# A change to a kernel

A Trainium2 kernel in raw Bass. Each change is traced through the code before it is run; then its result is given, and at the end why.

## The inputs

From the reference program:

~~~python
D_MODEL = 1024
BATCH = 1
SEQ = 2048
DEPTH = 1
DEC_BATCH = 8
DEC_SEQ = 16
PAST_LEN = 128
CHUNK = 64
D_MIX = D_MODEL
D_A = D_MIX // 2
D_B = D_MIX - D_A
N_GROUPS_A = 4
GROUP_DIM_A = D_A // N_GROUPS_A
GMLP_CHUNK = 128
N_HEADS_B = 8
HEAD_DIM_B = D_B // N_HEADS_B
LEFT_CHUNKS = 8
BAND = (LEFT_CHUNKS + 1) * CHUNK
MAX_REL = 128
N_REL = 2 * MAX_REL + 1
D_IN = 3 * D_A + 4 * D_B
ALPHA = (2 * DEPTH) ** 0.25
BETA = (8 * DEPTH) ** -0.25
LN_EPS = 1e-5
kernel_name = "hybrid_gmlp_bandattn_stream_step"
_drawn_inputs = setup_inputs
def setup_inputs(seed: int = 0) -> dict:
    key = jax.random.key(seed)
    ks = jax.random.split(key, 13)
    kv_past = min(LEFT_CHUNKS * CHUNK, PAST_LEN)
    def nrm(k, shape):
        return jax.random.normal(k, shape, jnp.float32)
    return {
        'x_prompt': nrm(ks[0], (BATCH, SEQ, D_MODEL)),
        'x_sample': nrm(ks[1], (DEC_BATCH, DEC_SEQ, D_MODEL)),
        'cache_k': nrm(ks[2], (DEPTH, DEC_BATCH, kv_past, N_HEADS_B, HEAD_DIM_B)),
        'cache_v': nrm(ks[3], (DEPTH, DEC_BATCH, kv_past, N_HEADS_B, HEAD_DIM_B)),
        'w_in': nrm(ks[4], (DEPTH, D_MODEL, D_IN)) * (D_MODEL ** -0.5),
        'w_sgu': nrm(ks[5], (DEPTH, N_GROUPS_A, GMLP_CHUNK, GMLP_CHUNK)) * (GMLP_CHUNK ** -0.5),
        'b_sgu': 1.0 + 0.1 * nrm(ks[6], (DEPTH, N_GROUPS_A, GMLP_CHUNK)),
        'ln_v_g': 1.0 + 0.1 * nrm(ks[7], (DEPTH, D_A)),
        'ln_v_b': 0.02 * nrm(ks[8], (DEPTH, D_A)),
        'rel_bias': 0.2 * nrm(ks[9], (DEPTH, N_HEADS_B, N_REL)),
        'w_out': nrm(ks[10], (DEPTH, D_MIX, D_MODEL)) * (D_MIX ** -0.5 * BETA),
        'ln_g': 1.0 + 0.1 * nrm(ks[11], (DEPTH, D_MODEL)),
        'ln_b': 0.02 * nrm(ks[12], (DEPTH, D_MODEL)),
    }
def setup_inputs(seed=0):
    import zlib
    import numpy as np
    out = dict(_drawn_inputs(seed))
    spreads = {}
    factors = {'b_sgu': 4.051, 'ln_v_b': 2.957, 'rel_bias': 8.0, 'ln_b': 2.906}
    for name, (base, spread) in spreads.items():
        noise = np.random.default_rng([zlib.crc32(name.encode()), seed]).standard_normal(out[name].shape)
        drawn = base * np.exp(spread * noise) if base else spread * noise
        out[name] = __import__('jax').numpy.asarray(drawn.astype(out[name].dtype))
    for name, factor in factors.items():
        out[name] = (out[name] * factor).astype(out[name].dtype)
    return out
~~~

## The kernel

This version passes the check below. Parts that the changes do not touch are left out, as marked.

~~~python
import numpy as np
import concourse.bass as bass
from concourse import mybir
from contextlib import ExitStack
P = 128
D = 1024
KC = D // P
HK = KC // 2
SEQ = 2048
SB, SN = 8, 16
T = SEQ + SB * SN
TILES = T // P
PTILES = SEQ // P
GRP = 4
HD = 64
HEADS = 8
PAST = 128
SKEYS = PAST + SN
WIN = 640
CLIP = 128
REL = 6 * P
KEEP = 512
NEAR = 320
ALPHA = 2.0 ** 0.25
EPS = 1e-5
QSCALE = -(HD ** -0.5)
MASKED = 3.0e38
KR = 6
TAIL = 4
IDLE_PRODUCTS = 8
HALF_S = SB * SN // 2
ORDER = np.concatenate([np.arange(0, 1536), np.arange(SEQ, SEQ + HALF_S), np.arange(1536, SEQ),
                        np.arange(SEQ + HALF_S, T)])
PASSES = 2
WIDTH = [512, 576]
SPLIT = [1, 2]
BLOCK_AT = [(0, 512), (1024, 1600)]
BLOCK_TILE = [(0, 4), (8, 12)]
PAIRS = [("u", 0), ("za", 0), ("u", 2), ("za", 2), ("k", 0), ("k", 2), ("q", 0), ("q", 2), ("z", 0), ("z", 2)]
NP = len(PAIRS)
OPS = 7
ALL_PAIRS = PASSES * NP
SUM_OF = [0, 2, 0, 1, 0, 3, 2]
FINAL = [(0, 0), (1, 1), (1, 0), (0, 1)]
COPY_OF = [0, 2, 2, 1]
KO = [0, 1, 2, 3, 4, 5, 7, 6]
V_MID = 8
V_EARLY = 13
LAG = 4
def tile_seq(kind, t):
    return t if kind == "va" else TILES + 1 + t
def events():
    out = [("va", t) for t in range(TILES)]
    out += [("f", m, p) for m in range(NP) for p in range(OPS)]
    out += [("v", t) for t in range(V_MID)]
    out += [("f", m, p) for m in range(NP, ALL_PAIRS) for p in range(OPS)]
    return out + [("v", t) for t in range(V_MID, TILES)]
EVENTS = events()
DONE = {event: n + 1 for n, event in enumerate(EVENTS)}
def pair_of(m):
    return m // NP, PAIRS[m % NP][0], PAIRS[m % NP][1]
def unit_of(n):
    pas, kind, g0 = pair_of(n // 4)
    dg, tb = FINAL[n % 4]
    return pas, kind, g0 + dg, tb
NUNITS = 4 * ALL_PAIRS
def counted(kinds):
    out = {}
    for n in range(NUNITS):
        if unit_of(n)[1] in kinds:
            out[n] = len(out) + 1
    return out
U_COUNT = counted(("u",))
ZA_COUNT = counted(("za",))
HANDED = counted(("z", "za", "q", "k"))
U_UNITS = list(U_COUNT)
def stores():
    place, count, turn = {}, [0] * 4, 0
    def staged(event, slots, each):
        place[event] = [(s, count[s]) for s in slots]
        for s in slots:
            count[s] += each
# ... lines 83 to 98 left out
STAGED, STORES = stores()
def k_tail_stores():
    out, count = {}, [0, 0]
    for n in range(NUNITS):
        pas, kind, _, tb = unit_of(n)
        if pas and kind == "k":
            count[n % 2] += 1 + tb
            out[n] = count[n % 2]
    return out, count
KT_AFTER, KT_ALL = k_tail_stores()
def step_builds(step):
    m, p = divmod(step, OPS)
    pas = m // NP
    first, last = pas * NP * OPS, (pas + 1) * NP * OPS
    out = []
    if step - first in FIRST_IN:
        out += [("op", pas * NP, FIRST_IN[step - first])]
    b, p_b = divmod(step - LAG, OPS)
    if step - LAG >= first and b + 1 < (pas + 1) * NP:
        out.append(("op", b + 1, p_b))
    return out + [("piece", pas + 1, j) for j in PIECES_IN.get(last - step, ())]
FIRST_IN = {0: 3, 1: 6}
FIRST_EARLY = [0, 1, 2, 4, 5]
PIECES_IN = {4: (0,), 3: (1,), 2: (2,), 1: (3, 4)}
PIECES_AFTER = [5, 7, 6]
def builds():
    out = [("piece", 0, j) for j in KO]
    for pas in range(PASSES):
        out += [("op", pas * NP, p) for p in FIRST_EARLY]
        for step in range(pas * NP * OPS, (pas + 1) * NP * OPS):
            out += step_builds(step)
        out += [("piece", pas + 1, j) for j in PIECES_AFTER]
    return {what: n + 1 for n, what in enumerate(out)}
BUILT = builds()
X_FIRST = [(kc, p) for kc in range(HK) for p in range(4)]
X_REST = [(kc, p) for p in range(4, OPS) for kc in range(HK)]
X_IN_TILE = [{}, {}]
# ... lines 136 to 138 left out
X_IN_STEP = {step: X_REST[3 * step:3 * step + 3] for step in range(4)}
def x_pieces(pas, kc, p):
    return pas * HK * OPS + (X_FIRST + X_REST).index((kc, p)) + 1
XT_ORDER = [("va", 0, 0), ("va", 1, 0), ("va", 0, 1), ("va", 1, 1)]
XT_ORDER += [("va", t, h) for t in range(2, TILES) for h in range(2)]
XT_ORDER += [("v", t, h) for t in range(TILES) for h in range(2)]
XT_COUNT = {half: n + 1 for n, half in enumerate(XT_ORDER)}
XT_PLACES = 7
def xt_place(kind, t, h):
    if kind == "v" and h == 0 and t in (1, V_MID + 1):
        return 6
    if tile_seq(kind, t) % 2:
        return 2 + h
    return 4 + h if kind == "v" and t > V_MID else h
TOKEN_TILES = [e for e in EVENTS if e[0] in ("va", "v")]
def xt_loads_before(kind, t, h):
    seq = tile_seq(kind, t)
    return sum(tile_seq(*e) % 2 == seq % 2 and tile_seq(*e) < seq for e in TOKEN_TILES)
def xt_user_before(kind, t, h):
    had = [e for e in TOKEN_TILES if xt_place(*e, h) == xt_place(kind, t, h) and tile_seq(*e) < tile_seq(kind, t)]
    return had[-1] if had else None
def tile_number(kind, t):
    return t + 1 + (TILES if kind == "v" else 0)
def key_tiles(t):
    return min(t, 4) + 1
UNITS = [(t, p) for t in range(PTILES) for p in range(GRP)]
NU = len(UNITS)
def turned_copies(u):
    return 3 if key_tiles(UNITS[u][0]) > 4 else 1
def before(count):
    out = [0]
    for u in range(NU):
        out.append(out[-1] + count(u))
    return out
COPIES_BEFORE = before(turned_copies)
TURNED_BEFORE = before(lambda u: 4 if key_tiles(UNITS[u][0]) > 4 else 2)
V_CYCLES = TILES - V_EARLY
CYCLES = V_CYCLES + 2 * TILES
START = [V_CYCLES + 2 * n for n in range(TILES)]
STORE = [START[n] + (3 if n < TILES - TAIL else 2) for n in range(TILES)]
X_LOAD = [V_CYCLES, V_CYCLES] + [STORE[n - 2] for n in range(2, TILES)]
POOL_TILES = TILES - TAIL
SLOTS = 4
WO_IN = {V_CYCLES - 2: [(), (0,)], V_CYCLES - 1: [(1,), (2, 3)], V_CYCLES: [(4, 5), (6, 7)]}
STREAM_IN = [V_CYCLES + 3 + 2 * b for b in range(SB)]
def at_cycle(cycle, later):
    return [b for b in range(SB) if STREAM_IN[b] + later == cycle]
def key_runs(t):
    if t == 2:
        return [(0, 1, 0), (0, 3, P)]
    if t < 4:
        return [(0, t + 1, 0)]
    first = (t - 4) % KR
    n = 2 if KR - first in (1, 2) else 3
    return [(first, n, 512 - n * P), ((first + n) % KR, 5 - n, 512)]
def score_columns(t):
    return (key_runs(t)[0][2], 512 if t == 2 else key_tiles(t) * P)
def skewed(s_skew, heads, queries, past, keys):
    first = WIN - 1 - past
    flat = s_skew.rearrange("h i m -> h (i m)")[heads, first:first + queries * REL]
    return flat.rearrange("h (i m) -> i h m", m=REL)[:, :, 0:keys]
def hybrid_stream_step(nc, x, x_t, x_tiles, w_tok, w_pair, w_o, w_sgu, b_sgu, ln_v_g, ln_v_b, ln_v_cols, rel_rev, ln_g, ln_b,
                       cache_k, cache_v, y_out, v_all, k_tail, gv_out):
    f32, f32r = mybir.dt.float32, mybir.dt.float32r
    ALU = mybir.AluOpType
    ACT = mybir.ActivationFunctionType
    ctx = ExitStack()
    with ctx:
        def dram(name, shape, dt=f32):
            return nc.dram_tensor(name, shape, dt).ap()
        def sem(name):
            return ctx.enter_context(nc.semaphore(name))
# ... lines 211 to 218 left out
        def at(name, offset, shape, dt=f32):
            return nc.alloc_sbuf_tensor_at(name, [P, *shape], dt, offset=base + offset)
# ... lines 221 to 229 left out
        copy_at = 8 * HK * WIDTH[1] * OPS
        copies = [at(f"copy{j}", copy_at + 4 * WIDTH[1] * i, [WIDTH[1]]) for j, i in enumerate((1, 0, 2))]
        s1 = at("s1", copy_at + 8192, [HK, P])
        ring_at = copy_at + 10240
# ... lines 234 to 264 left out
        slab = ctx.enter_context(nc.sbuf_tensor("slab", [P, (here + base - nc.sbuf_base) // 4], f32))
# ... lines 266 to 297 left out
        s_ps = [ctx.enter_context(nc.psum_tensor(f"s_ps{h}", [P, 1024], f32)) for h in range(2)]
        pt_both = ctx.enter_context(nc.psum_tensor("pt_ps", [P, 2, 8, HD], f32))
        oo_ps = ctx.enter_context(nc.psum_tensor("oo_ps", [P, 1024], f32))
# ... lines 301 to 338 left out
        proj_done = sem("proj_done")
        tile_evac = sem("tile_evac")
        copied = sem("copied")
        added = sem("added")
        handed = sem("handed")
        u_gelu = sem("u_gelu")
# ... lines 345 to 413 left out
        FINISHED = counted(("z", "q", "k"))
        LAST_F = DONE["f", ALL_PAIRS - 1, OPS - 1]
        def sum_at(p, pas):
            held = sums[SUM_OF[p]]
            return held[:, 0, 0:WIDTH[0]] if SPLIT[pas] == 1 else held[:, :, 0:WIDTH[pas] // 2]
        def wide(held, pas):
            held = held[:, 0:WIDTH[pas]]
            return held if SPLIT[pas] == 1 else held.rearrange("p (c j) -> p c j", c=2)
        def unit_sum(n):
            pas, kind, _, tb = unit_of(n)
            return u[FINAL[n % 4][0]][tb] if kind == "u" else cs[n % 2]
        def key_slots(rows, i, first, count):
            if first + count <= KR:
                return k[rows, first:first + count, i, :]
            held = k[rows, first, i, :]
            return bass.AP(held.tensor, held.offset, [held.ap[0], [(1 - KR) * 2 * GRP * P, 2], [1, P]])
        def slot(unit, h):
            return (2 * unit + h) % SLOTS
        def out_bank(half):
            return s_ps[0][:, 0:512] if V_CYCLES + half > NU // 2 and half % 2 else out_ps[:]
        def out_free(half):
            return half - 1 if V_CYCLES + half > NU // 2 else half
        def has_fifth(unit):
            return 0 <= unit < NU and key_tiles(UNITS[unit][0]) > 4
        def closes_tile(unit):
            return 0 <= unit < NU and UNITS[unit][1] == GRP - 1
        block = ctx.enter_context(nc.Block())
        @block.sync
        def _(sp):
            def load_xt(kind, t, h):
                had = xt_user_before(kind, t, h)
                if had:
                    if h:
                        sp.wait_ge(proj_done, DONE[had])
                    else:
                        sp.wait_ge(xt_freed, tile_number(*had))
                sp.dma_start(xt_f[xt_place(kind, t, h)][:],
                             x_tiles[t, :, HK * h:HK * h + HK, :]).then_inc(xt_loaded[tile_seq(kind, t) % 2][h], 16)
            def load_xo(a, kc):
                for p, at_k, tb in ((0, kc, 0), (4, kc, 1), (6, HK + kc, 1), (3, HK + kc, 0)):
                    t0 = BLOCK_AT[a][tb]
                    sp.dma_start(xo_f[a][p][:, kc, :], x_t[:, at_k, t0:t0 + WIDTH[a]]).then_inc(xo_loaded[a][kc], 16)
            def store_mix(t):
                sp.wait_ge(mix_copied, t + 1)
                s = STAGED["va", t][0][0]
                held = st[s][:, 0:512].rearrange("p (g t) -> p g t", g=GRP)
                if t < PTILES:
                    t0 = t * P + (HALF_S if t >= 12 else 0)
                    sp.dma_start(s_mix[:, :, t0:t0 + P].rearrange("g c t -> c g t"), held).then_inc(st_stored[s], 16)
                else:
                    for tb in range(2):
                        t0 = BLOCK_AT[1][tb] + KEEP
                        sp.dma_start(s_mix[:, :, t0:t0 + HALF_S].rearrange("g c t -> c g t"),
                                     held[:, :, tb * HALF_S:(tb + 1) * HALF_S]).then_inc(st_stored[s], 16)
            def load_mixb(j):
                pas, _, g, tb = unit_of(U_UNITS[j])
                t0 = BLOCK_AT[pas][tb]
                sp.dma_start(mixb[j % 2][:, 0:WIDTH[pas]], s_mix[g, :, t0:t0 + WIDTH[pas]]).then_inc(mixb_loaded[j % 2], 16)
# ... lines 472 to 495 left out
            def mixb_after(n):
                if n in U_COUNT:
                    j = U_COUNT[n] - 1
                    if j + 2 < len(U_UNITS) and j + 2 not in (8, 9):
                        sp.wait_ge(u_mixed, j + 1)
                        load_mixb(j + 2)
            def store_v(t):
                s = STAGED["v", t][0][0]
                sp.wait_ge(tile_evac, tile_number("v", t))
                sp.dma_start(v_all[t * P:t * P + P, :], st[s][:, 0:512]).then_inc(st_stored[s], 16)
            def load_qk(t):
                sp.dma_start(q[t % 2][:].bitcast(f32), s_q[t].rearrange("c a g j -> c (a g) j")).then_inc(qk_loaded[t % 2], 16)
                sp.dma_start(k[:, t % KR].bitcast(f32), s_k[t].rearrange("c a g j -> c (a g) j")).then_inc(qk_loaded[t % 2], 16)
            def load_v(t):
                s, before = STAGED["v", t][0]
                sp.wait_ge(st_stored[s], 16 * (before + 1))
                sp.dma_start(v[t % KR][:], v_all[t * P:t * P + P, :]).then_inc(v_loaded[t % 2], 16)
            def load_z(t):
                sp.dma_start(z[t % 2][:], s_z[t]).then_inc(z_loaded[t % 2], 16)
            def load_y(n):
                if n >= 2:
                    sp.wait_ge(out_done, 2 * n - 2)
                sp.dma_start(yr[n % 2][:, 0:GRP, :], s_y[n]).then_inc(y_loaded[n % 2], 16)
            def load_x(n):
                if n >= 2:
                    sp.wait_ge(r_stored[n % 2], 16 * (n // 2))
                sp.dma_start(r[n % 2][:], x[n * P:n * P + P, :]).then_inc(r_loaded[n % 2], 16)
            def load_wo(j):
                h, k0 = j // 4, 2 * (j % 4)
                sp.dma_start(wo_raw[h][:, k0:k0 + 2, :], w_o[h, :, k0:k0 + 2, :]).then_inc(wo_loaded[j], 16)
            def load_keys(b):
                sp.dma_start(kt[:, :, 0:PAST], cache_k[b, :, :, :]).then_inc(k_loaded, 16)
            def load_values(b):
                sp.dma_start(vc[:], cache_v[b, :, :]).then_inc(vs_loaded, 16)
                sp.dma_start(vnew[0:SN, :], v_all[SEQ + b * SN:SEQ + b * SN + SN, :]).then_inc(vs_loaded, 16)
# ... lines 531 to 567 left out
            for pas in range(PASSES):
                for m in range(NP * pas, NP * pas + NP):
                    for p in range(OPS):
# ... lines 571 to 585 left out
                        if m == NP * pas + NP - 1 and p == 0:
# ... lines 587 to 591 left out
                            load_xt("v", t + 1, 0)
                sp.wait_ge(added, 4 * NP * (pas + 1) - 1)
                load_xt("v", V_MID * pas + 1, 1)
                store_unit(4 * NP * (pas + 1) - 1)
                if pas == 0:
                    sp.wait_ge(added, 4 * NP)
                    for t in range(V_MID):
                        if t < HK:
# ... lines 600 to 716 left out
        def _(pool):
# ... lines 718 to 729 left out
            def sum_x(a, j):
                kc, i = divmod(j, 4)
                out, first, second = ((1, 4, 0), (2, 6, 1), (4, 6, 4), (5, 3, 2))[i]
                done = 16 * a + j
                if i == 0:
                    pool.wait_ge(xo_loaded[a][kc], 64)
                if done:
                    pool.wait_ge(x_summed, done)
                nc.gpsimd.tensor_tensor(xo_f[a][out][:, kc, :], xo_f[a][first][:, kc, :], xo_f[a][second][:, kc, :],
                                        ALU.subtract).then_inc(x_summed, 1)
# ... lines 740 to 760 left out
            def gate_u(n):
                if n not in U_COUNT:
                    return
                pas, _, _, tb = unit_of(n)
                j = U_COUNT[n] - 1
                held = unit_sum(n)[:, 0:WIDTH[pas]]
                pool.wait_ge(mix_scaled, j + 1)
                pool.wait_ge(u_gelu, j + 1)
                nc.gpsimd.tensor_tensor(held, held, mixb[j % 2][:, 0:WIDTH[pas]], ALU.mult).then_inc(u_mixed, 1)
# ... lines 770 to 829 left out
        def _(act):
            def load_piece(stage, j):
                act.dma_start(wp_raw[:, j, 1, :], w_tok[min(stage, 1), :, j, :]).then_inc(piece_loaded[j], 16)
            def load_block(m, j):
                act.dma_start(blocks[j][:], w_pair[m % NP, j, :, :, :]).then_inc(block_loaded[j], 16)
            def w_high_part(what):
                if what[0] == "piece":
                    _, stage, j = what
                    act.wait_ge(piece_loaded[j], 16 * (stage + 1))
                    nc.scalar.activation(wp[:, j, 0, :], wp_raw[:, j, 1, :], ACT.Copy).then_inc(w_high, 1)
                    return
                _, m, p = what
# ... lines 842 to 847 left out
                if p in (0, 3, 5):
                    act.wait_ge(block_loaded[{0: 0, 3: 1, 5: 3}[p]], 16 * (m + 1))
                else:
                    act.wait_ge(w_summed, 4 * m + {1: 1, 2: 2, 4: 3, 6: 4}[p])
                nc.scalar.activation(wf[:, p, 0], operand[p][:], ACT.Copy).then_inc(w_high, 1)
            def xt_high_part(kind, t, h):
                b = xt_place(kind, t, h)
                act.wait_ge(xt_loaded[tile_seq(kind, t) % 2][h], 16 * (xt_loads_before(kind, t, h) + 1))
                nc.scalar.activation(xt_h[b][:], xt_f[b][:], ACT.Copy).then_inc(xt_high, 1)
            def xo_high_part(a, kc, p):
                if p in (0, 3, 6):
                    act.wait_ge(xo_loaded[a][kc], 64)
                else:
                    act.wait_ge(x_summed, 16 * a + 4 * kc + {1: 1, 2: 2, 4: 3, 5: 4}[p])
                nc.scalar.activation(xo_h[a][p][:, kc, :], xo_f[a][p][:, kc, :], ACT.Copy).then_inc(xo_high, 1)
            def copy_mix(t):
                s, stored = STAGED["va", t][0]
                act.wait_ge(mix_done, t + 1)
                if stored:
                    act.wait_ge(st_stored[s], 16 * stored)
                nc.scalar.activation(st[s][:, 0:512], mix_ps[t % 2], ACT.Copy).then_inc(mix_copied, 1)
            def normalise_va(t):
                act.wait_ge(shift_v_ready, t + 1)
                nc.scalar.activation(st[t % 2][:, 0:512], st[t % 2][:, 0:512], ACT.Identity, bias=shift_v[:],
                                     scale=rstd_v[:]).then_inc(vn_ready, 1)
            def copy_sum(m, p):
                if p not in (0, 2, 4):
                    return
                act.wait_ge(proj_done, DONE["f", m, p])
                if m and p < 4:
                    act.wait_ge(added, 4 * m - 3 if p == 0 else 4 * m)
                pas = m // NP
                nc.scalar.activation(wide(copies[p // 2], pas), sum_at(p, pas), ACT.Copy).then_inc(copied, 1)
            def hand(n):
                pas, kind, g, tb = unit_of(n)
                held = unit_sum(n)[:, 0:WIDTH[pas]]
                act.wait_ge(added, n + 1)
                if kind == "u":
                    nc.scalar.activation(held, held, ACT.Gelu).then_inc(u_gelu, 1)
                    return
                s, stored = STAGED["unit", n][0]
                if stored:
                    act.wait_ge(st_stored[s], 16 * stored)
                out = st[s][:, 0:WIDTH[pas]]
                if kind in ("z", "za"):
                    nc.scalar.activation(out, held, ACT.Tanh, scale=0.5).then_inc(handed, 1)
                    return
                scale = QSCALE if kind == "q" else 1.0
                if pas:
                    nc.scalar.activation((qs if kind == "q" else ks)[:, g, tb * HALF_S:(tb + 1) * HALF_S],
                                         held[:, KEEP:WIDTH[1]], ACT.Copy, scale=scale)
                nc.scalar.activation(out.bitcast(f32r), held, ACT.Copy, scale=scale).then_inc(handed, 1)
            def copy_v(t):
                s, stored = STAGED["v", t][0]
                act.wait_ge(proj_done, DONE["v", t])
                act.wait_ge(st_stored[s], 16 * stored)
                nc.scalar.activation(st[s][:, 0:512], tile_ps[2 * (t % 2)], ACT.Copy).then_inc(tile_evac, 1)
            for j in KO[:2]:
                load_piece(0, j)
            act.wait_ge(const_ready, 2)
            nc.scalar.activation(spare[:], eps[:], ACT.Copy)
            for j in KO[2:]:
                load_piece(0, j)
# ... lines 911 to 941 left out
            for pas in range(PASSES):
                first, last = NP * pas * OPS, NP * (pas + 1) * OPS
                for step in range(first, last):
# ... lines 945 to 957 left out
                    if step == first + 2:
                        act.wait_ge(w_ready, BUILT["op", m, 0])
                        act.wait_ge(w_summed, 4 * m + 3)
                        load_block(m + 1, 0)
                    if p == 5 and m + 2 < ALL_PAIRS and m + 1 < NP * (pas + 1):
                        act.wait_ge(w_ready, BUILT["op", m + 1, 0])
                        act.wait_ge(w_summed, 4 * (m + 1) + 3)
                        load_block(m + 2, 0)
                    if p in (1, 2, 3) and m + 1 < (NP * (pas + 1) if p == 1 else ALL_PAIRS):
                        act.wait_ge(w_ready, BUILT["op", m, {1: 3, 2: 4, 3: 5}[p]])
                        if p == 1:
# ... lines 969 to 1006 left out
            def copy_turned(unit):
# ... lines 1008 to 1010 left out
                if n > 4:
                    act.wait_ge(turned, TURNED_BEFORE[unit] + 2)
                    for half in range(2):
                        held = pt[unit % 2][:, 8:10, HD * half:HD * half + HD]
                        nc.scalar.activation(held, fifth_ps[half].rearrange("p (g t) -> p g t", g=2), ACT.Copy).then_inc(pt_copied, 1)
                act.wait_ge(turned, TURNED_BEFORE[unit + 1])
                if unit == 1:
                    act.wait_ge(ya_full, len(ZA_COUNT))
                m = min(8, 2 * n)
                held = pt[unit % 2][:, 0:m, :].rearrange("p g (h t) -> p h g t", h=2)
                nc.scalar.activation(held, pt_both[:, :, 0:m, :], ACT.Copy).then_inc(pt_copied, 1)
            def exponent(unit, h):
                if not 0 <= unit < NU:
                    return
                n = score_columns(UNITS[unit][0])[1]
                s = slot(unit, h)
                act.wait_ge(biased, 2 * unit + h + 1)
                nc.scalar.activation(prob[s][:, 0:n], prob[s][:, 0:n], ACT.Exp, bias=low[:, s:s + 1], scale=-1.0,
                                     accum_out=den[:, s:s + 1]).then_inc(expd, 1)
            def stream_exponent(b):
                act.wait_ge(s_biased, b + 1)
                nc.scalar.activation(prob_s[:], prob_s[:], ACT.Exp, bias=low[:, SLOTS:SLOTS + 1], scale=-1.0,
                                     accum_out=den[:, SLOTS:SLOTS + 1]).then_inc(s_expd, 1)
            def place_stream(b):
                at_b = slice(b * SN, b * SN + SN)
                if b == 0:
                    act.wait_ge(qd_zero, 1)
                else:
                    act.wait_ge(s_scored, b)
                nc.scalar.activation(kt[:, :, PAST:SKEYS], ks[:, :, at_b], ACT.Copy).then_inc(q_ready, 1)
                nc.scalar.activation(qd[0:HD, :, 0:SN], qs[0:HD, :, at_b], ACT.Copy).then_inc(q_ready, 1)
                nc.scalar.activation(qd[HD:P, :, SN:2 * SN], qs[HD:P, :, at_b], ACT.Copy).then_inc(q_ready, 1)
            def copy_stream(b):
                if b == 0:
                    act.wait_ge(st_stored[0], 16 * STORES[0])
                else:
                    act.wait_ge(s_weighed, b)
                act.wait_ge(s_turned, 2 * (b + 1))
                nc.scalar.activation(pts[:, 0, :], s_ps[0][:, 0:P], ACT.Copy).then_inc(s_copied, 1)
                nc.scalar.activation(pts[0:SN, 1, :], s_ps[0][0:SN, P:2 * P], ACT.Copy).then_inc(s_copied, 1)
            def keep_sums(b):
                if b:
                    act.wait_ge(so_back, b)
                act.wait_ge(s_weighed, b + 1)
                nc.scalar.activation(so[:], o_ps[:, 0:P], ACT.Copy).then_inc(so_kept, 1)
            def y_high_part(n):
                act.wait_ge(y_loaded[n % 2], 16 * (n // 2 + 1))
                if n < PTILES:
                    act.wait_ge(gated, n + 1)
                    nc.scalar.activation(yh[n % 2][:], yr[n % 2][:], ACT.Copy).then_inc(y_high, 1)
                else:
                    act.wait_ge(ys_ready, 2 * SB)
                    nc.scalar.activation(yh[n % 2][:, GRP:KC, :], ysb[:], ACT.Copy)
                    nc.scalar.activation(yh[n % 2][:, 0:GRP, :], yr[n % 2][:, 0:GRP, :], ACT.Copy).then_inc(y_high, 1)
            def centre(n):
                act.wait_ge(shifted, n + 1)
                nc.scalar.activation(r[n % 2][:], r[n % 2][:], ACT.Identity, bias=shift[n % 2][:],
                                     scale=rstd[n % 2][:]).then_inc(centred, 1)
            def high_wo(j):
                h, k0 = j // 4, 2 * (j % 4)
                held = (slice(None), slice(k0, k0 + 2), slice(None))
                act.wait_ge(wo_loaded[j], 16)
                nc.scalar.activation(wo_h[h][held], wo_raw[h][held], ACT.Copy).then_inc(wo_high, 1)
            for cycle in range(CYCLES):
                copy_turned(2 * cycle - 2)
# ... lines 1076 to 1114 left out
        def _(dve):
            def w_low_part(what):
                dve.wait_ge(w_high, BUILT[what])
                if what[0] == "piece":
                    j = what[2]
                    nc.vector.tensor_tensor(wp[:, j, 1, :], wp_raw[:, j, 1, :], wp[:, j, 0, :].bitcast(f32),
                                            ALU.subtract).then_inc(w_ready, 1)
                else:
                    p = what[2]
                    nc.vector.tensor_tensor(wf[:, p, 1], operand[p][:], wf[:, p, 0].bitcast(f32),
                                            ALU.subtract).then_inc(w_ready, 1)
            def xt_low_part(kind, t, h):
                b = xt_place(kind, t, h)
                dve.wait_ge(xt_high, XT_COUNT[kind, t, h])
                nc.vector.tensor_tensor(xt_l[b][:], xt_f[b][:], xt_h[b][:].bitcast(f32),
                                        ALU.subtract).then_inc(xt_ready, 1)
            def xo_low_part(a, kc, p):
                dve.wait_ge(xo_high, x_pieces(a, kc, p))
                dve.wait_ge(x_summed, 16 * a + 4 * kc + 4)
                nc.vector.tensor_tensor(xo_l[a][p][:, kc, :], xo_f[a][p][:, kc, :], xo_h[a][p][:, kc, :].bitcast(f32),
                                        ALU.subtract).then_inc(xo_ready, 1)
            def add_sums(m, p):
                if p < 3:
                    return
                n, pas = 4 * m + p - 3, m // NP
                if n == 4:
                    dve.wait_ge(rel_stored, 32)
                if n == 5:
                    dve.wait_ge(gv_stored, 16)
                if n - 2 in KT_AFTER:
                    dve.wait_ge(kf_stored[n % 2], 16 * KT_AFTER[n - 2])
                dve.wait_ge(proj_done, DONE["f", m, p])
                dve.wait_ge(copied, 3 * m + (1 if p == 3 else 3))
                nc.vector.tensor_tensor(wide(unit_sum(n), pas), sum_at(p, pas) if p != 4 else sum_at(1, pas),
                                        wide(copies[COPY_OF[p - 3]], pas), ALU.add).then_inc(added, 1)
            def finish_unit(n):
                pas, kind, _, tb = unit_of(n)
                if kind == "u":
                    return
                src = unit_sum(n)[:, 0:WIDTH[pas]]
                held = st[STAGED["unit", n][0][0]][:, 0:WIDTH[pas]]
                dve.wait_ge(handed, HANDED[n])
                if kind == "z":
                    nc.vector.scalar_tensor_tensor(out=held, in0=held, scalar=1.0, in1=src, op0=ALU.add,
                                                   op1=ALU.mult).then_inc(finished, 1)
                if kind == "za":
                    nc.vector.scalar_tensor_tensor(out=held, in0=held, scalar=1.0, in1=src, op0=ALU.add,
                                                   op1=ALU.mult).then_inc(za_scaled, 1)
                    dve.wait_ge(za_scaled, ZA_COUNT[n])
                    dve.wait_ge(u_mixed, ZA_COUNT[n])
                    nc.vector.scalar_tensor_tensor(out=held, in0=held, scalar=0.5,
                                                   in1=u[FINAL[n % 4][0]][tb][:, 0:WIDTH[pas]],
                                                   op0=ALU.mult, op1=ALU.mult).then_inc(ya_full, 1)
                if kind in "qk":
                    s_low, stored = STAGED["unit", n][1]
                    if stored:
                        dve.wait_ge(st_stored[s_low], 16 * stored)
                    nc.vector.scalar_tensor_tensor(out=st[s_low][:, 0:WIDTH[pas]].bitcast(f32r), in0=src,
                                                   scalar=QSCALE if kind == "q" else 1.0, in1=held,
                                                   op0=ALU.mult, op1=ALU.subtract).then_inc(finished, 1)
            nc.vector.memset(st[3][:, 0:P], 1.0).then_inc(warm_ready, 1)
            w_low_part(("piece", 0, KO[0]))
# ... lines 1177 to 1301 left out
            def add_stream_bias(b):
                if b == 0:
                    dve.wait_ge(sbias_loaded, 16 * HEADS)
                    dve.wait_ge(st_stored[0], 16 * STORES[0])
                else:
                    dve.wait_ge(s_turned, 2 * b)
                dve.wait_ge(s_scored, b + 1)
                dve.nop(nofuse=True)
                nc.vector.tensor_tensor_reduce(out=prob_s[:], in0=s_ps[0][:, 0:SKEYS], in1=sbias[:], scale=1.0,
                                               scalar=MASKED, op0=ALU.add, op1=ALU.min,
                                               accum_out=low[:, SLOTS:SLOTS + 1]).then_inc(s_biased, 1)
            def normalise(unit, h):
                if not 0 <= unit < NU:
                    return
                t, _ = UNITS[unit]
                lo, n = P if t == 2 else 0, score_columns(t)[1]
                s, count = slot(unit, h), 2 * unit + h + 1
                dve.wait_ge(expd, count)
                nc.vector.reciprocal(rden[:, s:s + 1], den[:, s:s + 1]).then_inc(rden_ready, 1)
                dve.wait_ge(rden_ready, count)
                nc.vector.tensor_scalar(prob[s][:, lo:n], prob[s][:, lo:n], rden[:, s:s + 1], None,
                                        ALU.mult).then_inc(normed, 1)
            def normalise_stream(b):
                dve.wait_ge(s_expd, b + 1)
                nc.vector.reciprocal(rden[:, SLOTS:SLOTS + 1], den[:, SLOTS:SLOTS + 1]).then_inc(s_rden_ready, 1)
                dve.wait_ge(s_rden_ready, b + 1)
                nc.vector.tensor_scalar(prob_s[:], prob_s[:], rden[:, SLOTS:SLOTS + 1], None, ALU.mult).then_inc(s_normed, 1)
            def gate(t):
                dve.wait_ge(z_loaded[t % 2], 16 * (t // 2 + 1))
                if t >= 2:
                    dve.wait_ge(out_done, 2 * t - 2)
                dve.wait_ge(weighed, GRP * (t + 1))
                nc.vector.scalar_tensor_tensor(out=yr[t % 2][:, GRP:KC, :],
                                               in0=o_ps[:].rearrange("p (g t) -> p g t", g=GRP), scalar=0.5,
                                               in1=z[t % 2][:], op0=ALU.mult, op1=ALU.mult).then_inc(gated, 1)
            def gate_stream(b):
                at_b = slice(b * SN, b * SN + SN)
                dve.wait_ge(zs_loaded, 16)
                if b == 0:
                    dve.wait_ge(st_stored[2], 16 * STORES[2])
                dve.wait_ge(so_back, b + 1)
                o = s_ps[1][:, P:2 * P].rearrange("p (g t) -> p g t", g=GRP)
                for h in range(2):
                    rows = slice(HD * h, HD * h + HD)
                    nc.vector.scalar_tensor_tensor(out=ysb[rows, :, at_b], in0=o[rows, :, SN * h:SN * h + SN],
                                                   scalar=0.5, in1=zs[rows, :, at_b], op0=ALU.mult,
                                                   op1=ALU.mult).then_inc(ys_ready, 1)
            def residual(n, h):
                at_h = slice(512 * h, 512 * h + 512)
                if h == 0:
                    dve.wait_ge(r_loaded[n % 2], 16 * (n // 2 + 1))
                dve.wait_ge(out_done, 2 * n + h + 1)
                nc.vector.scalar_tensor_tensor(out=r[n % 2][:, at_h], in0=r[n % 2][:, at_h], scalar=ALPHA,
                                               in1=out_bank(2 * n + h), op0=ALU.mult, op1=ALU.add).then_inc(out_read, 1)
            def statistics(n, h):
                at_h = slice(512 * h, 512 * h + 512)
                dve.wait_ge(out_read, 2 * n + h + 1)
                nc.vector.bn_stats(stats_o[:, 6 * h:6 * h + 6], r[n % 2][:, at_h]).then_inc(half_stats, 1)
            def moments(n):
                if n >= 2:
                    dve.wait_ge(rstd_ready, n - 1)
                    dve.wait_ge(centred, min(n - 1, POOL_TILES))
                dve.wait_ge(half_stats, 2 * n + 2)
                dve.nop(nofuse=True)
                nc.vector.bn_aggr(mv[n % 2][:], stats_o[:]).then_inc(mv_ready, 1)
# ... lines 1367 to 1379 left out
            def biases(unit):
                if unit < NU:
                    for h in range(2):
                        add_bias(unit, h)
            def low_wo(j):
                h, k0 = j // 4, 2 * (j % 4)
                held = (slice(None), slice(k0, k0 + 2), slice(None))
                dve.wait_ge(wo_high, j + 1)
                nc.vector.tensor_tensor(wo_l[h][held], wo_raw[h][held], wo_h[h][held].bitcast(f32),
                                        ALU.subtract).then_inc(wo_done, 1)
            def y_low_part(n):
                dve.wait_ge(y_high, n + 1)
                if n < PTILES:
                    nc.vector.tensor_tensor(yl[n % 2][:], yr[n % 2][:], yh[n % 2][:].bitcast(f32),
                                            ALU.subtract).then_inc(y_split, 1)
                else:
                    nc.vector.tensor_tensor(yl[n % 2][:, GRP:KC, :], ysb[:], yh[n % 2][:, GRP:KC, :].bitcast(f32), ALU.subtract)
                    nc.vector.tensor_tensor(yl[n % 2][:, 0:GRP, :], yr[n % 2][:, 0:GRP, :],
                                            yh[n % 2][:, 0:GRP, :].bitcast(f32), ALU.subtract).then_inc(y_split, 1)
# ... lines 1399 to 1417 left out
                if n >= 0:
                    residual(n, h)
                for b in at_cycle(cycle, 0):
                    add_stream_bias(b)
                biases(2 * cycle + 1)
                if n >= 0:
                    statistics(n, h)
                    if h == 1:
                        moments(n)
                        if n >= POOL_TILES:
                            finish(n)
                if 1 <= cycle < V_CYCLES - 1:
                    for h in range(2):
                        xt_low_part("v", V_EARLY + cycle + 1, h)
                if cycle in WO_IN:
                    for j in WO_IN[cycle][1]:
                        low_wo(j)
        @block.tensor
        def _(pe):
            def project_tile(kind, t, h0, h1):
                out = tile_ps[t % 4 if kind == "va" else 2 * (t % 2)]
                first, last = (kind, t) in (("v", 0), ("v", V_MID)), (kind, t) in (("va", TILES - 1), ("v", V_MID - 1))
                if h0 == 0:
                    if kind == "v":
                        pe.wait_ge(tile_evac, tile_number(kind, t) - 2)
                    elif t >= 4:
                        pe.wait_ge(tile_evac, t - 3)
                    if (kind, t) == ("v", V_MID):
                        pe.wait_ge(copied, 3 * ALL_PAIRS)
                    if (kind, t) == ("v", V_MID + 1):
                        pe.wait_ge(added, 4 * ALL_PAIRS - 3)
                for h in range(h0, h1):
                    pe.wait_ge(xt_ready, XT_COUNT[kind, t, h])
                    b = xt_place(kind, t, h)
                    for i in range(HK):
                        kc = KO[HK * h + i]
                        if first:
                            pe.wait_ge(w_ready, BUILT["piece", 1 if t == 0 else 2, kc])
                        for a, (xx, side) in enumerate(((xt_h, 0), (xt_h, 1), (xt_l, 0))):
                            made = nc.tensor.matmul(out, xx[b][:, kc % HK, :], wp[:, kc, side, :],
                                                    start=(h, i, a) == (0, 0, 0), stop=(h, i, a) == (1, HK - 1, 2))
                            if (h, i, a) == (1, 0, 0):
                                made.then_inc(xt_freed, 1)
                        if last and (h, i) != (1, HK - 1):
                            made.then_inc(w_freed, 1)
                if h1 == 2:
                    made.then_inc(proj_done, 1)
            def mix(t):
                if t == 0:
                    pe.wait_ge(const_ready, 6)
                    for row, held in zip(row_ps, (wt, wts)):
                        nc.tensor.matmul(row[:], st[3][:, 0:P], held[:].rearrange("p g t -> p (g t)"),
                                         start=True, stop=True).then_inc(row_sums, 1)
                pe.wait_ge(vn_ready, t + 1)
                if t == 1:
                    pe.wait_ge(mix_b_ready, GRP)
                if t >= 2:
                    pe.wait_ge(mix_copied, t - 1)
                for g in range(GRP):
                    made = nc.tensor.matmul(mix_ps[t % 2][:, g * P:(g + 1) * P], st[t % 2][:, g * P:(g + 1) * P],
                                            (wt if t < PTILES else wts)[:, g, :], start=True, stop=True)
                made.then_inc(mix_done, 1)
            def product(m, p):
                pas = m // NP
                if m % NP == 0:
                    pe.wait_ge(xo_ready, x_pieces(pas, HK - 1, p))
                    if p == 0 and pas:
                        pe.wait_ge(tile_evac, tile_number("v", V_MID - 2))
                    if p == 1 and not pas:
                        pe.wait_ge(tile_evac, TILES - 1)
                    if p == 3:
                        pe.wait_ge(tile_evac, tile_number("v", V_MID - 1) if pas else TILES)
                    if p == 1:
                        pe.wait_ge(mix_b_ready, 2 * GRP)
                    if p == 5:
                        pe.wait_ge(mix_copied, TILES)
                pe.wait_ge(w_ready, BUILT["op", m, p])
                if p == 0 and m:
                    pe.wait_ge(copied, 3 * m)
                if p == 1 and m:
                    pe.wait_ge(added, 4 * m)
                if p in (2, 4):
                    pe.wait_ge(copied, 3 * m + p // 2)
                if p == 6:
                    pe.wait_ge(added, 4 * m + 2)
                n = WIDTH[pas] // SPLIT[pas]
                for c in range(SPLIT[pas]):
                    out = sums[SUM_OF[p]][:, c, 0:n]
                    for kc in range(HK):
                        for a, (side, xx) in enumerate(((0, xo_h), (0, xo_l), (1, xo_h))):
                            made = nc.tensor.matmul(out, wf[:, p, side, kc, :], xx[pas][p][:, kc, c * n:(c + 1) * n],
                                                    start=kc == 0 and a == 0 and p in (0, 1, 3, 5),
                                                    stop=kc == HK - 1 and a == 2, skip_group_check=True)
                made.then_inc(proj_done, 1)
            pe.wait_ge(warm_ready, 1)
            for _ in range(IDLE_PRODUCTS):
                nc.tensor.matmul(out_ps[:, 0:P], st[3][:, 0:P], st[3][:, 0:P], start=True, stop=True)
            for i, kc in enumerate(KO):
                h, j = i // HK, kc % HK
                pe.wait_ge(w_high, BUILT["piece", 0, kc])
                for t in range(2):
                    if i % HK == 0:
                        pe.wait_ge(xt_high, XT_COUNT["va", t, h])
                    made = nc.tensor.matmul(tile_ps[t], xt_h[xt_place("va", t, h)][:, j, :], wp[:, kc, 0, :], start=i == 0, stop=False)
                    if i == HK:
                        made.then_inc(xt_freed, 1)
                pe.wait_ge(w_ready, BUILT["piece", 0, kc])
                for t in range(2):
                    nc.tensor.matmul(tile_ps[t], xt_h[xt_place("va", t, h)][:, j, :], wp[:, kc, 1, :], start=False, stop=False)
                if i % HK == 0:
                    pe.wait_ge(xt_ready, XT_COUNT["va", 1, h])
                for t in range(2):
                    made = nc.tensor.matmul(tile_ps[t], xt_l[xt_place("va", t, h)][:, j, :], wp[:, kc, 0, :], start=False, stop=i == KC - 1)
                    if i == KC - 1:
                        made.then_inc(proj_done, 1)
            for t in range(2, TILES):
                project_tile("va", t, 0, 1)
                mix(t - 2)
                project_tile("va", t, 1, 2)
            for pas in range(PASSES):
                for m in range(NP * pas, NP * pas + NP):
                    for p in range(OPS):
                        product(m, p)
                        if (m, p) == (0, 0):
                            mix(TILES - 2)
                        if (m, p) == (0, 2):
                            mix(TILES - 1)
                if pas == 0:
                    for t in range(V_MID):
                        project_tile("v", t, 0, 2)
            for t in range(V_MID, V_EARLY):
                project_tile("v", t, 0, 2)
            def scores(unit):
                if unit >= NU:
                    return
                t, p = UNITS[unit]
                if p == 0:
                    pe.wait_ge(qk_loaded[t % 2], 32 * (t // 2 + 1))
                if unit == 0:
                    pe.wait_ge(copied, 3 * ALL_PAIRS)
                    pe.wait_ge(added, NUNITS)
                if (t, p) == (4, 0):
                    pe.wait_ge(tile_evac, 2 * TILES)
                if unit > 0:
                    pe.wait_ge(biased, 2 * unit)
                if unit % 2:
                    for b in at_cycle(unit // 2, 0):
                        pe.wait_ge(s_biased, b + 1)
                    for b in at_cycle(unit // 2, 1):
                        pe.wait_ge(s_copied, 2 * (b + 1))
                    for b in at_cycle(unit // 2, 3):
                        pe.wait_ge(ys_ready, 2 * (b + 1))
                runs = key_runs(t)
                for first, count, at_c in runs:
                    if at_c == 512 and has_fifth(unit - 2):
                        pe.wait_ge(pt_copied, COPIES_BEFORE[unit - 2] + 2)
                    for i, (a, c) in enumerate(((0, 0), (0, 1), (1, 0))):
                        for h in range(2):
                            rows = slice(HD * h, HD * h + HD)
                            last = nc.tensor.matmul(s_ps[h][:, at_c:at_c + count * P], q[t % 2][rows, a * GRP + p, :],
                                                    key_slots(rows, c * GRP + p, first, count),
                                                    start=i == 0, stop=i == 2)
                            if i == 2 and first == runs[-1][0] and at_c == runs[-1][2]:
                                last.then_inc(scored, 1)
            def stream_scores(b, cycle):
                pe.wait_ge(k_loaded, 16 * (b + 1))
                pe.wait_ge(q_ready, 3 * (b + 1))
                pe.wait_ge(biased, 4 * cycle + 2)
                for p in range(GRP):
                    last = nc.tensor.matmul(s_ps[0][2 * SN * p:2 * SN * (p + 1), 0:SKEYS], qd[:, p, :], kt[:, p, :],
                                            start=True, stop=True)
                last.then_inc(s_scored, 1)
            def turn(unit):
# ... lines 1591 to 1606 left out
                if unit == 0:
                    pe.wait_ge(added, NUNITS)
                else:
                    pe.wait_ge(pt_copied, COPIES_BEFORE[unit])
# ... lines 1611 to 1619 left out
            def turn_stream(b, cycle):
                pe.wait_ge(s_normed, b + 1)
                pe.wait_ge(biased, 4 * cycle + 2)
                nc.tensor.transpose(s_ps[0][:, 0:P], prob_s[:, 0:PAST], ident[:]).then_inc(s_turned, 1)
                nc.tensor.transpose(s_ps[0][0:SN, P:2 * P], prob_s[:, PAST:SKEYS], ident[:]).then_inc(s_turned, 1)
            def weigh(unit):
# ... lines 1626 to 1629 left out
                if p == 0:
                    if t:
                        pe.wait_ge(gated, t)
                    else:
                        pe.wait_ge(added, NUNITS)
                    streams = len([b for b in range(SB) if STREAM_IN[b] + 2 <= 2 * t + 1])
                    if streams:
# ... lines 1637 to 1646 left out
            def weigh_stream(b, cycle):
                pe.wait_ge(s_copied, 2 * (b + 1))
                pe.wait_ge(gated, (cycle - 1) // 2)
                pe.wait_ge(vs_loaded, 32 * (b + 1))
                for src, vals in ((pts[:, 0, :], vc), (pts[0:SN, 1, :], vnew)):
                    n = PAST if vals is vc else SN
                    for g in range(GRP):
                        cols = slice(2 * SN * g, 2 * SN * (g + 1))
                        last = nc.tensor.matmul(o_ps[cols, 0:P], src[:, cols], vals[0:n, g * P:(g + 1) * P],
                                                start=vals is vc, stop=vals is vnew, skip_group_check=True,
                                                tile_position=(0, 2 * SN * g))
                last.then_inc(s_weighed, 1)
            def turn_back(b, cycle):
                pe.wait_ge(so_kept, b + 1)
                pe.wait_ge(biased, 4 * cycle + 2)
                nc.tensor.transpose(s_ps[1][:, P:2 * P], so[:], ident[:]).then_inc(so_back, 1)
            def project_out(n, h, c0, c1):
# ... lines 1664 to 1668 left out
                if c0 == 0:
                    if half:
                        pe.wait_ge(out_read, out_free(half))
                    else:
                        pe.wait_ge(added, NUNITS)
                for c in range(c0, c1):
                    for a, (y, w) in enumerate(((yh, wo_h), (yh, wo_l), (yl, wo_h))):
# ... lines 1676 to 1679 left out
            def middle(cycle):
                if cycle < V_CYCLES:
                    project_tile("v", V_EARLY + cycle, 0, 2 if cycle == V_CYCLES - 1 else 1)
                    return
                n, h = divmod(cycle - V_CYCLES, 2)
                project_out(n, h, 0, 4)
                for b in at_cycle(cycle, 3):
                    turn_back(b, cycle)
                project_out(n, h, 4, 8)
# ... lines 1689 to 1726 left out
def kernel(x_prompt, x_sample, cache_k, cache_v, w_in, w_sgu, b_sgu, ln_v_g, ln_v_b, rel_bias, w_out, ln_g, ln_b):
# ... lines 1728 to 1732 left out
    args = {n: nc.dram_tensor(n, a.shape, mybir.dt.from_np(a.dtype), kind="ExternalInput").ap()
            for n, a in arrays.items()}
    outs = {"y_out": (T, D), "v_all": (T, HEADS * HD), "k_tail": (GRP, P, T - SEQ + KEEP), "gv_out": (SB * SN, 512)}
    for n, shape in outs.items():
        args[n] = nc.dram_tensor(n, shape, mybir.dt.float32, kind="ExternalOutput").ap()
# ... lines 1738 to 1747 left out
~~~

## The check

Each version is built for the chip and then run in the instruction-level simulator with its race detector on. The run must end, and the outputs must be finite and agree with the reference within bounds. A version can fail by a data race, a semaphore race, a deadlock, NaN or inf, wrong values, a read of memory that it has not written, or a refusal by the build. The simulator fills memory that was never written with NaN and refuses most reads of bytes that still belong to an earlier tile.

## Change 1, to the kernel above

~~~diff
--- before.py
+++ after.py
@@ -42,7 +42,7 @@
 ALL_PAIRS = PASSES * NP
 SUM_OF = [0, 2, 0, 1, 0, 3, 2]
 FINAL = [(0, 0), (1, 1), (1, 0), (0, 1)]
-COPY_OF = [0, 2, 2, 1]
+COPY_OF = [0, 0, 2, 1]
 KO = [0, 1, 2, 3, 4, 5, 7, 6]
 V_MID = 8
 V_EARLY = 13
@@ -873,10 +873,13 @@
             def copy_sum(m, p):
                 if p not in (0, 2, 4):
                     return
+                pas = m // NP
+                if p == 4:
+                    act.wait_ge(added, 4 * m + 1)
+                    nc.scalar.activation(wide(copies[0], pas), sum_at(1, pas), ACT.Copy).then_inc(copied, 1)
                 act.wait_ge(proj_done, DONE["f", m, p])
                 if m and p < 4:
-                    act.wait_ge(added, 4 * m - 3 if p == 0 else 4 * m)
-                pas = m // NP
+                    act.wait_ge(added, 4 * m - 2 if p == 0 else 4 * m)
                 nc.scalar.activation(wide(copies[p // 2], pas), sum_at(p, pas), ACT.Copy).then_inc(copied, 1)
             def hand(n):
                 pas, kind, g, tb = unit_of(n)
@@ -1144,8 +1147,8 @@
                 if n - 2 in KT_AFTER:
                     dve.wait_ge(kf_stored[n % 2], 16 * KT_AFTER[n - 2])
                 dve.wait_ge(proj_done, DONE["f", m, p])
-                dve.wait_ge(copied, 3 * m + (1 if p == 3 else 3))
-                nc.vector.tensor_tensor(wide(unit_sum(n), pas), sum_at(p, pas) if p != 4 else sum_at(1, pas),
+                dve.wait_ge(copied, 4 * m + (1 if p == 3 else 4))
+                nc.vector.tensor_tensor(wide(unit_sum(n), pas), sum_at(p, pas) if p != 4 else wide(copies[2], pas),
                                         wide(copies[COPY_OF[p - 3]], pas), ALU.add).then_inc(added, 1)
             def finish_unit(n):
                 pas, kind, _, tb = unit_of(n)
@@ -1443,7 +1446,7 @@
                     elif t >= 4:
                         pe.wait_ge(tile_evac, t - 3)
                     if (kind, t) == ("v", V_MID):
-                        pe.wait_ge(copied, 3 * ALL_PAIRS)
+                        pe.wait_ge(copied, 4 * ALL_PAIRS)
                     if (kind, t) == ("v", V_MID + 1):
                         pe.wait_ge(added, 4 * ALL_PAIRS - 3)
                 for h in range(h0, h1):
@@ -1493,13 +1496,13 @@
                         pe.wait_ge(mix_copied, TILES)
                 pe.wait_ge(w_ready, BUILT["op", m, p])
                 if p == 0 and m:
-                    pe.wait_ge(copied, 3 * m)
+                    pe.wait_ge(copied, 4 * m)
                 if p == 1 and m:
                     pe.wait_ge(added, 4 * m)
                 if p in (2, 4):
-                    pe.wait_ge(copied, 3 * m + p // 2)
+                    pe.wait_ge(copied, 4 * m + p // 2)
                 if p == 6:
-                    pe.wait_ge(added, 4 * m + 2)
+                    pe.wait_ge(copied, 4 * m + 3)
                 n = WIDTH[pas] // SPLIT[pas]
                 for c in range(SPLIT[pas]):
                     out = sums[SUM_OF[p]][:, c, 0:n]
@@ -1554,7 +1557,7 @@
                 if p == 0:
                     pe.wait_ge(qk_loaded[t % 2], 32 * (t // 2 + 1))
                 if unit == 0:
-                    pe.wait_ge(copied, 3 * ALL_PAIRS)
+                    pe.wait_ge(copied, 4 * ALL_PAIRS)
                     pe.wait_ge(added, NUNITS)
                 if (t, p) == (4, 0):
                     pe.wait_ge(tile_evac, 2 * TILES)
~~~

### Trace

1. Hunks in order.
 - `COPY_OF` becomes `[0, 0, 2, 1]`: the p=4 add takes `copies[0]`.
 - `copy_sum`: at p=4 an extra ScalarE copy of `sum_at(1, pas)` (sums[2], PSUM) into `copies[0]` (SBUF), after `added` 4m+1, incrementing `copied`. The p=0 wait goes from 4m-3 to 4m-2.
 - `add_sums`: `copied` thresholds become 4m+1 and 4m+4; the p=4 in0 becomes `copies[2]`.
 - `project_tile` ("v", V_MID): `copied` 4*ALL_PAIRS.
 - `product`: thresholds 4m, 4m+p//2; p=6 waits on `copied` 4m+3 instead of `added` 4m+2.
 - `scores`, unit 0: `copied` 4*ALL_PAIRS.

2. The count of `copied`. Each pair makes copies at p=0 (one), p=2 (one) and p=4 (two), all on ScalarE. For m=0 the values are 1 (copies[0] from p0), 2 (copies[1]), 3 (copies[0] from sums[2]) and 4 (copies[2]). For m=7 they are 29, 30, 31, 32; for m=19, 77 to 80. ALL_PAIRS is 20, so 4*ALL_PAIRS=80 is the last value. Every printed wait was rescaled: p0 of m waits 4m, p2 waits 4m+1, p4 waits 4m+2. Whether an unprinted line also waits on `copied` cannot be seen. One engine increments the semaphore through its FIFO, so each value has one meaning.

3. Is the arithmetic the same? `SUM_OF = [0, 2, 0, 1, 0, 3, 2]`. Before, the p=4 unit was sums[2] (holding p1 only) plus copies[2]. Now it is copies[2] plus copies[0], and copies[0] holds the copied sums[2]. The p=3 add still takes `COPY_OF[0]`=0, p=5 takes 2, p=6 takes 1. The values match provided copies[0] is the right generation at each read, which the following steps test.

4. Could the extra copy read sums[2] before p1 finishes? The added block stands before `act.wait_ge(proj_done, DONE["f", m, p])`, so p=4's own wait does not cover it. ScalarE passed `DONE["f", m, 2]` in `copy_sum(m, 2)`, and `proj_done` rises from matmuls that complete in program order, so p1 is complete. In addition `added` 4m+1 comes from an add that waited on p3. The read is ordered.

5. Could p6 change sums[2] under that copy? p6 accumulates into sums[2] (p=6 is not in the `start` list). It now waits `copied` 4m+3, which for m=0 is 3, exactly the new copy's increment. VectorE's p=4 add no longer touches sums[2], so dropping `added` 4m+2 removes no protection of that bank. The remaining reader is the p=6 add, after `proj_done` of p6. The next pair's p1 overwrites sums[2] after `added` 4(m+1), so after that add.

 What else did the removed wait order? p6 reads `wf` and `xx`, guarded by `w_ready` and `xo_ready`, and it writes nothing but sums[2]. Nothing printed depends on the lost edge.

6. Bank conflicts. While ScalarE reads sums[2], TensorE may be running p4 (sums[0]) or p5 (sums[3]), and VectorE may read nothing earlier than sums[1]. The p=4 add now reads SBUF only, and the p=5 add waits for p5 and `copied` 4m+4, then reads sums[3]. No second engine is in sums[2], given that the sums lie in separate banks; their allocation lines are left out.

7. copies[0] has two writers per pair. First write, p0 of m; reader, the p=3 add, which raises `added` to 4m+1. The second write waits `added` 4m+1: for m=0 this is 1, after the add of unit 0; for m=7 it is 29. So the first value was consumed. Second reader: the p=4 add, `added` 4m+2, which waits `copied` 4m+4 and so sees the second value complete. Next pair's p0 write waits `added` 4(m+1)-2 = 4m+2: for m=1 that is 2, after unit 1's add. The old value 4m-3 would have been one short, and the diff moved it. For m=19 the wait is 74, unit 73 (m=18, p=4). Closed.

8. copies[1] and copies[2]. The p=2 write waits `added` 4m, so all adds of the previous pair are finished, including the p=6 reader of copies[1] and the p=4 and p=5 readers of copies[2]. The p=4 write to copies[2] has no own wait, but ScalarE passed `added` 4m at p=2. For m=0 no earlier readers exist. The p=4 read of copies[2] needs `copied` 4m+4, its own write.

9. Do the new waits form a cycle? ScalarE at (m,4) now needs VectorE's add of (m,3). That add needs `proj_done` of p3 and `copied` 4m+1. p3 needs `w_ready` for op (m,3); with LAG 4 it is built in step 7(m-1)+3+4=7m, step (m,0). None of these comes from ScalarE's work after `copy_sum(m, 4)`.

 VectorE's earlier work in its queue is the remaining question. In step (m,3) the build is op (m,6) (7m+3-4 gives index 6 of the previous pair's count, hence op m,6), whose high part belongs to ScalarE's step (m,3), before (m,4). The loops that place `add_sums`, `finish_unit` and `copy_sum` are left out, so that order is not proved. Printed lines already have ScalarE lag VectorE by one step: at p=3 it waits `w_ready` of op (m,5), built in step (m,2), and at p=5 op (m+1,0), built in step (m,4). The new wait has the same distance.

 Unit 4m's add also needs its `cs` slot free, so `hand(4m-2)` must already precede it, from a unit of the previous pair. The store waits in `add_sums` (rel_stored at n=4, gv_stored at n=5, kf_stored) rest on earlier DMAs. p6 waits on the copy that the add of p3 releases. No cycle appears in what is printed.

10. Operand legality. The extra copy is PSUM to SBUF on ScalarE, fp32. The shapes match: pass 0, `held[:, 0, 0:512]` into [P,512]; pass 1, [P,2,288] into the `"p (c j) -> p c j"` view of 576. The p=4 add has two SBUF inputs, both on partition 0, so the start-quadrant hazard does not arise. The Trainium skill's SBUF page says such an input pair contends with GpSimd's reads; that costs time, not correctness.

11. Does a later tenant of the copies region get in early? The last use of copies[0] moved from the p=3 add to the p=4 add. Printed end-of-pass waits include `added` 4*NP*(pas+1)-1, 4*NP, 4*ALL_PAIRS and `copied` 80. ("v", V_MID+1) waits only `added` 4*ALL_PAIRS-3, but it writes PSUM, not copies. The aliases of this SBUF region are in left-out lines and are not guessed at.

12. Weighing. The riskiest new access is the second write of copies[0]. It is closed behind by `act.wait_ge(added, 4 * m + 1)` and ahead by the p=0 wait on `4 * m - 2`. The read of sums[2] is closed by p6's `copied` 4m+3. The residual doubts are an unseen wait on `copied`, an unseen alias of copies[0], and the unseen placing of the adds. The forecast is that the version passes.

Verdict before the run: it passes the check (chance of passing: 84 in 100).

### Result

The version passed the check. It also gave the right result on a Trainium2 chip.

## Why change 1 passed

A near version failed with a data race:

~~~text
PsumBankConflict: PSUM bank conflict (core 0): DVE READ(s_ps0) and the earlier Activation READ(s_ps0) both use PSUM bank 0, partitions 0-31, and nothing orders them: the earlier instruction is Activation instruction #151 and engine DVE is only synchronized with Activation instructions through #150.
Prior Instruction I-2046 : ACT Activation wait:S[proj_done]>=22 out=[dt.float32@copy2_98_set:[[576, 128], [1, 512]]] in=[dt.float32@s_ps0_set:[[1024, 128], [1, 512]], 0, 1, 0] func=ActivationFunctionType.Copy  update:S[copied]++1
[cut]
~~~

From that version to this one:

~~~diff
--- before.py
+++ after.py
@@ -1148,6 +1148,6 @@
                     dve.wait_ge(kf_stored[n % 2], 16 * KT_AFTER[n - 2])
                 dve.wait_ge(proj_done, DONE["f", m, p])
-                dve.wait_ge(copied, 4 * m + (1, 3, 4, 4)[p - 3])
-                nc.vector.tensor_tensor(wide(unit_sum(n), pas), sum_at(p, pas),
+                dve.wait_ge(copied, 4 * m + (1 if p == 3 else 4))
+                nc.vector.tensor_tensor(wide(unit_sum(n), pas), sum_at(p, pas) if p != 4 else wide(copies[2], pas),
                                         wide(copies[COPY_OF[p - 3]], pas), ALU.add).then_inc(added, 1)
             def finish_unit(n):
@@ -1498,5 +1498,4 @@
                 if p == 0 and m:
                     pe.wait_ge(copied, 4 * m)
-                    pe.wait_ge(added, 4 * m - 2)
                 if p == 1 and m:
                     pe.wait_ge(added, 4 * m)
~~~

The place most easily broken is the p=4 add. `SUM_OF[4]` is 0, so `sum_at(4, pas)` is the bank that ScalarE is still copying into `copies[2]`.

The near version's add read that bank after `copied` 4m+3, the count raised by the extra copy of `sum_at(1, pas)`. The message shows `wait:S[proj_done]>=22`: 17 "va" tiles plus five products, so m=0, p=4. Its output is `copy2`, and VectorE is ordered only through Activation #150, one instruction short of #151. Two reads of one bank by two engines count as a conflict: the message applies that rule, and the Trainium skill's PSUM page gives it for the chip, reads against reads included.

This version waits `4 * m + (1 if p == 3 else 4)`, which the copy into `copies[2]` itself raises, and takes `wide(copies[2], pas)` from SBUF. VectorE therefore no longer reads that bank at p=4, and the next pair's p=0 product needs only `copied` 4m before overwriting it.

The second use of `copies[0]` holds too. It is written after `added` 4m+1, read before `added` 4m+2, and rewritten only after `4 * m - 2` of the next pair. p=6 leaves sums[2] alone until `copied` 4m+3.

The trace in hindsight. The forecast was right. Steps 6 and 8 decided it: the p=4 add "reads SBUF only", and its read of `copies[2]` "needs `copied` 4m+4".

Step 9 is false in "Unit 4m's add also needs its `cs` slot free": for the "u" pairs, m=0, 2, 10 and 12, `unit_sum` returns `u[...]`, so no `cs` slot is involved. Its build steps are also wrong for the first pair of a pass, m=0 and 10: `FIRST_IN` builds op (m,6) in step (m,1), and `FIRST_EARLY` builds op (m,5) before the first step. Both are earlier than the trace says, so its conclusion stands. Step 8's "has no own wait" overlooks `act.wait_ge(added, 4 * m + 1)`, which stands ahead of that write in the same call.

The counts 1 to 4, 29 to 32, 77 to 80 and the wait of 74 recount correctly. The pass in the simulator settles the doubts of steps 2, 9 and 11 for that run: no unseen `copied` wait, loop placement or alias of `copies[0]` made it fail. All three rested on left-out lines.

To carry over. When an add is moved to a copied operand, check that its wait names the count raised by the last copy it depends on, and that no engine still reads the PSUM bank that the copying engine is reading.
